# Sum of squares for the RMS norms moved from the Scalar engine to the Vector engine

A Trainium2 kernel in raw Bass, reviewed for correctness before it was run.

## The reference

~~~python
import jax, jax.numpy as jnp
from jax import lax
import numpy as np
D_MODEL = 1024
BATCH = 1
SEQ = 512
DEPTH = 1
DEC_BATCH = 1
DEC_SEQ = 64
PAST_LEN = 256
CHUNK = 64
HEAD_DIM = 64
A_HEADS = 8
A_KV_HEADS = 2
A_GROUP = A_HEADS // A_KV_HEADS
WINDOW = 128
WIN_CHUNKS = WINDOW // CHUNK
B_HEADS = 8
FOX_BLOCK = 128
ROPE_THETA = 10000.0
ATTN_SCALE = HEAD_DIM ** -0.5
A_Q = A_HEADS * HEAD_DIM
A_KV = A_KV_HEADS * HEAD_DIM
B_W = B_HEADS * HEAD_DIM
IN_COLS = A_Q + 2 * A_KV + 3 * B_W + B_HEADS + 2 * D_MODEL
PEER_HEADS = 8
N_SUBKEYS = 128
N_EXPERTS = N_SUBKEYS * N_SUBKEYS
PEER_TOPK = 16
PEER_KEY_DIM = 256
PEER_HALF = PEER_KEY_DIM // 2
PEER_BLOCK = 128
RMS_EPS = 1e-6
FGATE_BIAS_INIT = 3.0
kernel_name = 'hybrid_swa_fox_peer_stream_step'
def rms_norm(x, g):
    xf = x.astype(jnp.float32)
    y = xf * lax.rsqrt(jnp.mean(xf * xf, axis=-1, keepdims=True) + RMS_EPS)
    return (y * g.astype(jnp.float32)).astype(x.dtype)
def rope(x, pos):
    half = HEAD_DIM // 2
    inv_freq = ROPE_THETA ** (-jnp.arange(half, dtype=jnp.float32) / half)
    ang = pos.astype(jnp.float32)[:, None] * inv_freq[None, :]
    cos = jnp.cos(ang)[None, :, None, :]
    sin = jnp.sin(ang)[None, :, None, :]
    xf = x.astype(jnp.float32)
    x1, x2 = xf[..., :half], xf[..., half:]
    return jnp.concatenate([x1 * cos - x2 * sin, x2 * cos + x1 * sin], axis=-1).astype(x.dtype)
def project_in(h, w_in, b_fgate):
    B, T, _ = h.shape
    p = jnp.einsum('btd,dc->btc', h, w_in)
    o1 = A_Q
    o2 = o1 + A_KV
    o3 = o2 + A_KV
    o4 = o3 + B_W
    o5 = o4 + B_W
    o6 = o5 + B_W
    o7 = o6 + B_HEADS
    o8 = o7 + D_MODEL
    qa, ka, va, qb, kb, vb, fraw, ga, gb = jnp.split(p, [o1, o2, o3, o4, o5, o6, o7, o8], axis=-1)
    qa = qa.reshape(B, T, A_HEADS, HEAD_DIM)
    ka = ka.reshape(B, T, A_KV_HEADS, HEAD_DIM)
    va = va.reshape(B, T, A_KV_HEADS, HEAD_DIM)
    qb = qb.reshape(B, T, B_HEADS, HEAD_DIM)
    kb = kb.reshape(B, T, B_HEADS, HEAD_DIM)
    vb = vb.reshape(B, T, B_HEADS, HEAD_DIM)
    logf = jax.nn.log_sigmoid(fraw.astype(jnp.float32) + b_fgate.astype(jnp.float32))
    return qa, ka, va, qb, kb, vb, logf, ga, gb
def with_sink(logits, sink):
    sink = jnp.broadcast_to(sink.astype(jnp.float32), logits.shape[:-1] + (1,))
    p = jax.nn.softmax(jnp.concatenate([logits, sink], axis=-1), axis=-1)
    return p[..., :-1]
def swa_prompt(q, k, v, sinks):
    B, S = q.shape[0], q.shape[1]
    nc = S // CHUNK
    padw = ((0, 0), (WINDOW, 0), (0, 0), (0, 0))
    kp = jnp.pad(k, padw).reshape(B, nc + WIN_CHUNKS, CHUNK, A_KV_HEADS, HEAD_DIM)
    vp = jnp.pad(v, padw).reshape(B, nc + WIN_CHUNKS, CHUNK, A_KV_HEADS, HEAD_DIM)
    kband = jnp.concatenate([kp[:, i:i + nc] for i in range(WIN_CHUNKS + 1)], axis=2)
    vband = jnp.concatenate([vp[:, i:i + nc] for i in range(WIN_CHUNKS + 1)], axis=2)
    key_pos = jnp.arange(nc)[:, None] * CHUNK - WINDOW + jnp.arange((WIN_CHUNKS + 1) * CHUNK)[None, :]
    valid = (key_pos >= 0)[None, :, None, None, None, :]
    qg = q.reshape(B, nc, CHUNK, A_KV_HEADS, A_GROUP, HEAD_DIM)
    s = jnp.einsum('bcqkgd,bcskd->bckgqs', qg, kband, preferred_element_type=jnp.float32) * ATTN_SCALE
    s = jnp.where(valid, s, -jnp.inf)
    p = with_sink(s, sinks.reshape(1, 1, A_KV_HEADS, A_GROUP, 1, 1))
    o = jnp.einsum('bckgqs,bcskd->bcqkgd', p.astype(v.dtype), vband)
    return o.reshape(B, S, A_Q)
def swa_step(q, k_new, v_new, cache_k, cache_v, sinks):
    Bd, T = q.shape[0], q.shape[1]
    k = jnp.concatenate([cache_k.astype(k_new.dtype), k_new], axis=1)
    v = jnp.concatenate([cache_v.astype(v_new.dtype), v_new], axis=1)
    qg = q.reshape(Bd, T, A_KV_HEADS, A_GROUP, HEAD_DIM)
    s = jnp.einsum('btkgd,bskd->bkgts', qg, k, preferred_element_type=jnp.float32) * ATTN_SCALE
    p = with_sink(s, sinks.reshape(1, A_KV_HEADS, A_GROUP, 1, 1))
    o = jnp.einsum('bkgts,bskd->btkgd', p.astype(v.dtype), v).reshape(Bd, T, A_Q)
    return o, k[:, -WINDOW:], v[:, -WINDOW:]
def fox_prompt(q, k, v, logf):
    B, S = q.shape[0], q.shape[1]
    nb = S // FOX_BLOCK
    Ft = jnp.cumsum(logf, axis=1).transpose(0, 2, 1)
    qb = q.reshape(B, nb, FOX_BLOCK, B_HEADS, HEAD_DIM).transpose(1, 0, 2, 3, 4)
    Fqb = Ft.reshape(B, B_HEADS, nb, FOX_BLOCK).transpose(2, 0, 1, 3)
    kpos = jnp.arange(S)
    def block(args):
        i, qi, Fi = args
        s = jnp.einsum('bqhd,bshd->bhqs', qi, k, preferred_element_type=jnp.float32) * ATTN_SCALE
        s = s + Fi[..., None] - Ft[:, :, None, :]
        qpos = i * FOX_BLOCK + jnp.arange(FOX_BLOCK)
        s = jnp.where(kpos[None, :] <= qpos[:, None], s, -jnp.inf)
        p = jax.nn.softmax(s, axis=-1)
        return jnp.einsum('bhqs,bshd->bqhd', p.astype(v.dtype), v)
    o = lax.map(block, (jnp.arange(nb), qb, Fqb))
    return o.transpose(1, 0, 2, 3, 4).reshape(B, S, B_W)
def fox_step(q, k_new, v_new, logf_new, cache_k, cache_v, cache_logf):
    Bd, T = q.shape[0], q.shape[1]
    P = cache_k.shape[1]
    k = jnp.concatenate([cache_k.astype(k_new.dtype), k_new], axis=1)
    v = jnp.concatenate([cache_v.astype(v_new.dtype), v_new], axis=1)
    lf = jnp.concatenate([cache_logf.astype(jnp.float32), logf_new], axis=1)
    Ft = jnp.cumsum(lf, axis=1).transpose(0, 2, 1)
    Fq = Ft[:, :, P:]
    s = jnp.einsum('bthd,bshd->bhts', q, k, preferred_element_type=jnp.float32) * ATTN_SCALE
    s = s + Fq[..., None] - Ft[:, :, None, :]
    mask = jnp.arange(P + T)[None, :] <= (P + jnp.arange(T))[:, None]
    s = jnp.where(mask, s, -jnp.inf)
    p = jax.nn.softmax(s, axis=-1)
    o = jnp.einsum('bhts,bshd->bthd', p.astype(v.dtype), v)
    return o.reshape(Bd, T, B_W)
def merge_out(ya, yb, ga, gb, w_a_out, w_b_out, w_out):
    za = jnp.einsum('btc,cd->btd', ya, w_a_out)
    zb = jnp.einsum('btc,cd->btd', yb, w_b_out)
    mixed = jax.nn.sigmoid(ga) * za + jax.nn.sigmoid(gb) * zb
    return jnp.einsum('btd,de->bte', mixed, w_out)
def peer_ffn(h, w_pq, sub_keys, u, v):
    B, T, D = h.shape
    n = B * T
    x = h.reshape(n, D)
    q = jnp.einsum('nd,dk->nk', x, w_pq).reshape(n, PEER_HEADS, 2, PEER_HALF)
    s = jnp.einsum('nhpd,hpkd->nhpk', q, sub_keys, preferred_element_type=jnp.float32)
    s_top, i_top = lax.top_k(s, PEER_TOPK)
    cand = s_top[:, :, 0, :, None] + s_top[:, :, 1, None, :]
    cand_idx = i_top[:, :, 0, :, None] * N_SUBKEYS + i_top[:, :, 1, None, :]
    best, sel = lax.top_k(cand.reshape(n, PEER_HEADS, PEER_TOPK * PEER_TOPK), PEER_TOPK)
    expert = jnp.take_along_axis(cand_idx.reshape(n, PEER_HEADS, -1), sel, axis=-1)
    gate = jax.nn.softmax(best, axis=-1)
    expert = expert.reshape(n, PEER_HEADS * PEER_TOPK)
    gate = gate.reshape(n, PEER_HEADS * PEER_TOPK).astype(h.dtype)
    npad = (-n) % PEER_BLOCK
    xp = jnp.pad(x, ((0, npad), (0, 0))).reshape(-1, PEER_BLOCK, D)
    ep = jnp.pad(expert, ((0, npad), (0, 0))).reshape(-1, PEER_BLOCK, PEER_HEADS * PEER_TOPK)
    gp = jnp.pad(gate, ((0, npad), (0, 0))).reshape(-1, PEER_BLOCK, PEER_HEADS * PEER_TOPK)
    def block(args):
        xb, eb, gb = args
        a = jnp.einsum('nd,ned->ne', xb, jnp.take(u, eb, axis=0))
        act = jax.nn.gelu(a, approximate=False) * gb
        return jnp.einsum('ne,ned->nd', act, jnp.take(v, eb, axis=0))
    out = lax.map(block, (xp, ep, gp)).reshape(-1, D)[:n]
    return out.reshape(B, T, D)
def layer_prompt(x, g_mix, w_in, b_fgate, sinks, w_a_out, w_b_out, w_out, g_ffn, w_pq, sub_keys, u, v):
    S = x.shape[1]
    pos = jnp.arange(S, dtype=jnp.int32)
    h = rms_norm(x, g_mix)
    qa, ka, va, qb, kb, vb, logf, ga, gb = project_in(h, w_in, b_fgate)
    qa = rope(qa, pos)
    ka = rope(ka, pos)
    ya = swa_prompt(qa, ka, va, sinks)
    yb = fox_prompt(qb, kb, vb, logf)
    x = x + merge_out(ya, yb, ga, gb, w_a_out, w_b_out, w_out)
    x = x + peer_ffn(rms_norm(x, g_ffn), w_pq, sub_keys, u, v)
    return x, ka[:, -WINDOW:], va[:, -WINDOW:], kb, vb, logf
def layer_step(x, c_swa_k, c_swa_v, c_fox_k, c_fox_v, c_fox_logf, g_mix, w_in, b_fgate, sinks,
               w_a_out, w_b_out, w_out, g_ffn, w_pq, sub_keys, u, v):
    T = x.shape[1]
    P = c_fox_k.shape[1]
    pos = P + jnp.arange(T, dtype=jnp.int32)
    h = rms_norm(x, g_mix)
    qa, ka, va, qb, kb, vb, logf, ga, gb = project_in(h, w_in, b_fgate)
    qa = rope(qa, pos)
    ka = rope(ka, pos)
    ya, nk, nv = swa_step(qa, ka, va, c_swa_k, c_swa_v, sinks)
    yb = fox_step(qb, kb, vb, logf, c_fox_k, c_fox_v, c_fox_logf)
    x = x + merge_out(ya, yb, ga, gb, w_a_out, w_b_out, w_out)
    x = x + peer_ffn(rms_norm(x, g_ffn), w_pq, sub_keys, u, v)
    return x, nk, nv, kb, vb, logf
def setup_inputs(seed: int = 0) -> dict:
    key = jax.random.key(seed)
    ks = jax.random.split(key, 20)
    f32 = jnp.float32
    def nrm(k, shape, scale):
        return jax.random.normal(k, shape, f32) * scale
    swa_rows = min(WINDOW, PAST_LEN)
    return {
        'x_prompt': nrm(ks[0], (BATCH, SEQ, D_MODEL), 1.0),
        'x_sample': nrm(ks[1], (DEC_BATCH, DEC_SEQ, D_MODEL), 1.0),
        'cache_swa_k': nrm(ks[2], (DEPTH, DEC_BATCH, swa_rows, A_KV_HEADS, HEAD_DIM), 1.0),
        'cache_swa_v': nrm(ks[3], (DEPTH, DEC_BATCH, swa_rows, A_KV_HEADS, HEAD_DIM), 1.0),
        'cache_fox_k': nrm(ks[4], (DEPTH, DEC_BATCH, PAST_LEN, B_HEADS, HEAD_DIM), 1.0),
        'cache_fox_v': nrm(ks[5], (DEPTH, DEC_BATCH, PAST_LEN, B_HEADS, HEAD_DIM), 1.0),
        'cache_fox_logf': jax.nn.log_sigmoid(FGATE_BIAS_INIT + nrm(ks[6], (DEPTH, DEC_BATCH, PAST_LEN, B_HEADS), 0.5)),
        'g_mix': 1.0 + nrm(ks[7], (DEPTH, D_MODEL), 0.02),
        'w_in': nrm(ks[8], (DEPTH, D_MODEL, IN_COLS), D_MODEL ** -0.5),
        'b_fgate': FGATE_BIAS_INIT + nrm(ks[9], (DEPTH, B_HEADS), 0.1),
        'sinks': nrm(ks[10], (DEPTH, A_HEADS), 0.5),
        'w_a_out': nrm(ks[11], (DEPTH, A_Q, D_MODEL), A_Q ** -0.5),
        'w_b_out': nrm(ks[12], (DEPTH, B_W, D_MODEL), B_W ** -0.5),
        'w_out': nrm(ks[13], (DEPTH, D_MODEL, D_MODEL), D_MODEL ** -0.5),
        'g_ffn': 1.0 + nrm(ks[14], (DEPTH, D_MODEL), 0.02),
        'w_pq': nrm(ks[15], (DEPTH, D_MODEL, PEER_HEADS * PEER_KEY_DIM), D_MODEL ** -0.5),
        'peer_sub_keys': nrm(ks[16], (DEPTH, PEER_HEADS, 2, N_SUBKEYS, PEER_HALF), PEER_HALF ** -0.5),
        'peer_u': nrm(ks[17], (DEPTH, N_EXPERTS, D_MODEL), D_MODEL ** -0.5),
        'peer_v': nrm(ks[18], (DEPTH, N_EXPERTS, D_MODEL), 0.2),
        'g_final': 1.0 + nrm(ks[19], (D_MODEL,), 0.02),
    }
def reference(x_prompt, x_sample, cache_swa_k, cache_swa_v, cache_fox_k, cache_fox_v, cache_fox_logf,
              g_mix, w_in, b_fgate, sinks, w_a_out, w_b_out, w_out, g_ffn, w_pq, peer_sub_keys,
              peer_u, peer_v, g_final):
    xp, xs = x_prompt, x_sample
    p_swa_k, p_swa_v, p_fox_k, p_fox_v, p_fox_lf = [], [], [], [], []
    s_swa_k, s_swa_v, s_fox_k, s_fox_v, s_fox_lf = [], [], [], [], []
    for l in range(DEPTH):
        xp, a, b, c, d, e = layer_prompt(xp, g_mix[l], w_in[l], b_fgate[l], sinks[l], w_a_out[l], w_b_out[l],
                                         w_out[l], g_ffn[l], w_pq[l], peer_sub_keys[l], peer_u[l], peer_v[l])
        p_swa_k.append(a); p_swa_v.append(b); p_fox_k.append(c); p_fox_v.append(d); p_fox_lf.append(e)
        xs, a, b, c, d, e = layer_step(xs, cache_swa_k[l], cache_swa_v[l], cache_fox_k[l], cache_fox_v[l],
                                       cache_fox_logf[l], g_mix[l], w_in[l], b_fgate[l], sinks[l], w_a_out[l],
                                       w_b_out[l], w_out[l], g_ffn[l], w_pq[l], peer_sub_keys[l], peer_u[l], peer_v[l])
        s_swa_k.append(a); s_swa_v.append(b); s_fox_k.append(c); s_fox_v.append(d); s_fox_lf.append(e)
    y_prompt = rms_norm(xp, g_final)
    y_sample = rms_norm(xs, g_final)
    return (y_prompt, y_sample,
            jnp.stack(p_swa_k), jnp.stack(p_swa_v), jnp.stack(p_fox_k), jnp.stack(p_fox_v), jnp.stack(p_fox_lf),
            jnp.stack(s_swa_k), jnp.stack(s_swa_v), jnp.stack(s_fox_k), jnp.stack(s_fox_v), jnp.stack(s_fox_lf))
_drawn_inputs = setup_inputs
def setup_inputs(seed=0):
    import zlib
    import numpy as np
    out = dict(_drawn_inputs(seed))
    spreads = {}
    factors = {'cache_fox_logf': 44.352, 'g_mix': 2.846, 'sinks': 64.0, 'g_ffn': 11.28, 'g_final': 7.998}
    for name, (base, spread) in spreads.items():
        noise = np.random.default_rng([zlib.crc32(name.encode()), seed]).standard_normal(out[name].shape)
        drawn = base * np.exp(spread * noise) if base else spread * noise
        out[name] = __import__('jax').numpy.asarray(drawn.astype(out[name].dtype))
    for name, factor in factors.items():
        out[name] = (out[name] * factor).astype(out[name].dtype)
    return out
~~~

## The kernel before

This version passed the check below.

Parts that the change does not touch are left out, as marked.

~~~python
from contextlib import ExitStack
import numpy as np
import concourse.bass as bass
from concourse import mybir
ALU = mybir.AluOpType
ACT = mybir.ActivationFunctionType
AX_X = mybir.AxisListType.X
F32 = mybir.dt.float32
U32 = mybir.dt.uint32
P = 128
D = 1024
KC = D // P
SEQ, DEC, PAST = 512, 64, 256
HD = 64
HEADS = 8
KV = 2
GRP = HEADS // KV
WINDOW = 128
SCALE = HD ** -0.5
EPS = 1e-6
MASKED = -1e30
REPLACED = -3e38
TILES = 5
ROWS = [P, P, P, P, DEC]
PART = {"A": (0, 1), "B": (2, 3, 4)}
TOKENS = {"A": 256, "B": 320}
TOPK = 16
NSUB = 128
GROUP = TOPK
RING = 8
DIAGS = 4
GROUPS_A = 2 * HEADS
GROUPS_SAMPLE = GROUPS_A + HEADS
GROUPS_LAST = GROUPS_SAMPLE + HEADS // 2
GROUPS = GROUPS_LAST + HEADS
UNROLLED, UNROLLED_SV = 24, GROUPS_LAST + 2
RATE_A, RATE_B = 1.75, 1.26
ATTENTION_COST, SELECT_COST = 1.0, 0.75
VECTOR_SLOTS, VECTOR_SLOTS_LATE, VECTOR_SLOTS_LAST = (2, 5, 7, 11, 13), (7, 15), (1, 4, 7, 10, 12, 14)
NORM_TILES = (0, 1, 2, 3, 4, 0, 1, 2, 3, 4, 0, 1, 2, 4, 3)
PROJ = [("qa", 0), ("qa", 1), ("kv", 0), ("qb", 0), ("qb", 1), ("kb", 0), ("kb", 1), ("vb", 0), ("vb", 1)]
PC = 256
STAGED = ("qa", "kv", "qb", "kb")
STAGES = 4
OUTPUTS_STORED = 2 + 2 + TILES + 2
BANKS = 4
TRI = 896
C_IDENT, C_CAUSAL, C_FOLD, C_COS, C_SIN, C_IOTA, C_END = 0, 128, 256, 512, 672, 832, 848
def part_of(t):
    return "A" if t in PART["A"] else "B"
def column_of(t):
    return P * (t - PART[part_of(t)][0])
def group_place(g):
    if g < GROUPS_A:
        return g % 2, g // 2
# ... lines 56 to 62 left out
def slots_of_pe(g):
    return [j for j in range(GROUP) if j not in slots_of_dve(g)]
def dve_before(g):
    return sum(len(slots_of_dve(i)) for i in range(g))
def pe_before(g):
# ... lines 68 to 91 left out
def output_items(part):
    out, waiting = [], []
    for q in range(4):
        for t in PART[part]:
            out.append((("wout", part, q, t), KC * 256 * 4 / 2400))
            if q == 3:
                out.append((("norm", 5 + t), 0.0))
                out += waiting
                waiting = [(("nt", 5 + t), 2.0)]
    return out + waiting
def project_items(part):
# ... lines 103 to 106 left out
    for n, (c, half) in enumerate(PROJ):
        for t in PART[part]:
# ... lines 109 to 113 left out
            last = half == 1 or c == "kv"
            waiting = (c, t) if last and c in STAGED else None
    early, late = out[:first], out[first:]
    for n, items in sorted(once.items(), reverse=True):
# ... lines 118 to 214 left out
def layer(nc, x_prompt, x_sample, w_proj, w_forget, w_merge, w_out, w_pq, sub_keys,
# ... lines 216 to 245 left out
    with ExitStack() as ctx:
        def sb(name, shape, dt=F32):
            return ctx.enter_context(nc.sbuf_tensor(name, shape, dt))
        def sem(name):
            return ctx.enter_context(nc.semaphore(name))
# ... lines 251 to 289 left out
        small = sb("small", [P, 4])
        experts = sb("experts", [P, GROUPS * GROUP], U32)
        gates = sb("gates", [P, GROUPS * GROUP])
        work = sb("work", [P, 1536])
        probs, probsT, y_rows = work[:, 0:512], work[:, 512:1024], work[:, 1024:1536]
# ... lines 295 to 299 left out
        fold = const[:, C_FOLD:C_FOLD + 2 * P].rearrange("p (w n) -> p w n", w=2)
        cos = const[:, C_COS:C_COS + 160].rearrange("p (t n) -> p t n", t=TILES)
        sin = const[:, C_SIN:C_SIN + 160].rearrange("p (t n) -> p t n", t=TILES)
        iota = const[:, C_IOTA:C_IOTA + TOPK]
        g_row = sb("g_row", [P, D])
        negF = sb("negF", [HEADS, SEQ])
        negF_s = sb("negF_s", [HEADS, PAST + DEC])
        bias_f = sb("bias_f", [P, HEADS])
        sink = sb("sink", [P, HEADS])
        neg_sink = sb("neg_sink", [P, HEADS])
        raw_f = sb("raw_f", [P, TILES, HEADS])
        f_tmp = sb("f_tmp", [P, 6, TILES * HEADS])
        logf = sb("logf", [P, TILES, HEADS])
        cache_f = sb("cache_f", [P, 2, HEADS])
        negm = sb("negm", [P, 2, HEADS])
        lsum = sb("lsum", [P, 2, HEADS])
        sink_e = sb("sink_e", [P, 2, HEADS])
        rinv = sb("rinv", [P, HEADS])
        stat = sb("stat", [P, 4, 15])
        diag = sb("diag", [P, DIAGS, P])
        dots_sb = sb("dots_sb", [P, 2, GROUP])
        gelu_sb = sb("gelu_sb", [P, 2, GROUP])
        weights_sb = sb("weights_sb", [P, 2, GROUP])
        idx_u = sb("idx_u", [P, 2, GROUP], U32)
        idx_v = sb("idx_v", [P, 2, GROUP], U32)
        scratch = v_ring[:].rearrange("p a d -> p (a d)")
        x_tmp = scratch[:, 0:2048].rearrange("p (t d) -> p t d", d=D)
        h_tmp = scratch[:, 2048:4096].rearrange("p (t d) -> p t d", d=D)
        tri = scratch[:, 4096:4096 + TRI]
        w_f = scratch[:, 4096 + TRI:4096 + TRI + KC * HEADS].rearrange("p (k n) -> p k n", k=KC)
        bank = [ctx.enter_context(nc.psum_tensor(f"bank{i}", [P, 512], F32)) for i in range(BANKS)]
        summed = [[ctx.enter_context(nc.psum_tensor(f"summed{a}{b}", [P, 512], F32)) for b in range(2)]
                  for a in range(2)]
        bank_full = [sem(f"bank_full{i}") for i in range(BANKS)]
        bank_used = [sem(f"bank_used{i}") for i in range(BANKS)]
        const_loaded = sem("const_loaded")
        x_tmp_loaded = [sem(f"x_tmp_loaded{i}") for i in range(2)]
        cache_loaded = sem("cache_loaded")
        keys_loaded = sem("keys_loaded")
        g_loaded = sem("g_loaded")
        w_loaded = [sem(f"w_loaded{i}") for i in range(3)]
        x_loaded = sem("x_loaded")
        squares_summed = sem("squares_summed")
        mean_ready = sem("mean_ready")
        root_ready = sem("root_ready")
        normed = sem("normed")
        roped = sem("roped")
        stage_stored = [sem(f"stage_stored{i}") for i in range(STAGES)]
        logf_step = sem("logf_step")
        rowmax_ready = sem("rowmax_ready")
        y_ready = sem("y_ready")
        mixed_ready = sem("mixed_ready")
        best_ready = sem("best_ready")
        exp_ready = sem("exp_ready")
        selected = sem("selected")
        vector_chain = sem("vector_chain")
        outputs_stored = sem("outputs_stored")
        y_stored = sem("y_stored")
        idx_copied = sem("idx_copied")
        paced = sem("paced")
        paced_scalar = sem("paced_scalar")
        u_landed = [sem(f"u_landed{i}") for i in range(RING)]
        v_landed = [sem(f"v_landed{i}") for i in range(RING)]
        u_free = sem("u_free")
        v_free = sem("v_free")
        v_taken = sem("v_taken")
        gelu_ready = sem("gelu_ready")
        weights_ready = sem("weights_ready")
        diag_ready = sem("diag_ready")
        collected = sem("collected")
        def bank_of(job):
            return bank[jobs[job] % BANKS]
        def full(eng, job):
            n = jobs[job]
            eng.wait_ge(bank_full[n % BANKS], n // BANKS + 1)
        def used(eng, job):
            n = jobs[job]
            eng.wait_ge(bank_used[n % BANKS], n // BANKS + 1)
        def release(job):
            return bank_used[jobs[job] % BANKS]
        def piece_ap(w):
            n = slot_of[pieces[w]]
            return w_ring[:, n, :] if n < 2 else vb[:].rearrange("p t d -> p (t d)")[:, 0:2048]
        def x_of(t):
            return x_part[part_of(t)][:, t - PART[part_of(t)][0], :]
        def h2_of(t):
            return h2[part_of(t)][:, t - PART[part_of(t)][0], :]
        def key_span(t, br):
            if br == "swa":
# ... lines 389 to 395 left out
        def group_x(g):
            return x_of(group_place(g)[0])
        def group_h(g):
            return h2_of(group_place(g)[0])
        def stage_stores(c, t):
            return int(c == "kb" or (c == "kv" and t >= 3))
# ... lines 402 to 406 left out
        def _(sp):
            def load_x_tmp(t):
                if t >= 2:
                    sp.wait_ge(normed, t - 1)
                src = x_prompt[P * t:P * t + P, :] if t < 4 else x_sample
                sp.dma_start(x_tmp[0:ROWS[t], t % 2, :], src).then_inc(x_tmp_loaded[t % 2], 16)
            def load_piece(n):
                kind, part, i = by_number[n]
                former = [m for m in range(n) if slot_of[m] == slot_of[n]]
                if former:
                    full(sp, last_job[by_number[former[-1]]])
                elif slot_of[n] == 2:
                    full(sp, ("values",) + units("B")[-1])
                    sp.wait_ge(outputs_stored, 16 * OUTPUTS_STORED)
                src = {"proj": w_proj, "merge": w_merge, "wout": w_out, "query": w_pq}[kind][i]
                sp.dma_start(piece_ap(by_number[n])[:, 0:src.shape[1]], src).then_inc(w_loaded[slot_of[n]], 16)
            load_x_tmp(0)
# ... lines 424 to 440 left out
            for n, w in enumerate(by_number):
# ... lines 442 to 449 left out
                if w[0] == "wout" and i == (0 if part == "A" else 1):
                    used(sp, ("gate", part, KC - 1, 3))
                    for t in PART[part]:
                        if t < 4:
                            sp.dma_start(x_of(t), x_prompt[P * t:P * t + P, :]).then_inc(x_loaded, 16)
                        else:
                            for half in range(2):
                                sp.dma_start(x_of(t)[DEC * half:DEC * half + DEC, :], x_sample).then_inc(x_loaded, 16)
                if w == ("query", "B", 0):
                    sp.wait_ge(normed, 10)
                    sp.dma_start(g_row[:], g_final.partition_broadcast(P)).then_inc(g_loaded, 16)
            for n in range(10, 15):
                t = NORM_TILES[n]
                sp.wait_ge(normed, n + 1)
                dst = y_prompt[P * t:P * t + P, :] if t < 4 else y_sample
                sp.dma_start(dst, h2_of(t)[0:ROWS[t], :]).then_inc(y_stored, 16)
            sp.wait_ge(y_stored, 16 * TILES)
        @block.gpsimd
        def _(pool):
# ... lines 469 to 482 left out
            def gather_v(g, par, j, looped=False):
                if looped:
                    pool.wait_ge(v_free, pe_before(g) + (j + 1 - RING))
                elif g * GROUP + j >= RING:
# ... lines 487 to 489 left out
                    else:
                        pool.wait_ge(v_taken, dve_before(g0) + slots_of_dve(g0).index(j0) + 1)
                gather(peer_v, v_ring, v_landed, idx_v[:, par, :], j, looped)
            for g in range(UNROLLED):
# ... lines 494 to 497 left out
                for j in range(GROUP):
                    gather_u(g, g % 2, j)
                    if g:
                        gather_v(g - 1, (g - 1) % 2, j)
            pool.wait_ge(selected, GROUPS)
            with pool.Fori(0, (GROUPS - UNROLLED) // 2) as p:
                for par in range(2):
# ... lines 505 to 515 left out
        def _(pe):
# ... lines 517 to 660 left out
            def attention(item):
                _, part, v = item
                us = units(part)
                if v < len(us):
# ... lines 665 to 668 left out
                    if v == 0:
                        for pt in PART[part]:
                            for cc in ("qa", "kv"):
                                used(pe, ("tr", cc, pt))
                    if v == len(us) // 2:
                        for pt in PART[part]:
                            for cc in ("qb", "kb"):
                                used(pe, ("tr", cc, pt))
                            for piece in (7, 8):
                                used(pe, ("proj", piece, pt))
                        used(pe, ("cumulate", 1))
                    job = ("scores", t, br, h)
                    ps = take_bank(job)
# ... lines 682 to 693 left out
                if 0 <= v - 1 < len(us):
                    t, br, h = us[v - 1]
                    r = ROWS[t]
                    job = ("pt", t, br, h)
                    used(pe, ("scores", t, br, h))
                    ps = take_bank(job)
                    for b, (kn, _v) in enumerate(key_span(t, br)[2]):
# ... lines 701 to 703 left out
                if 0 <= v - 2 < len(us):
                    t, br, h = us[v - 2]
                    r = ROWS[t]
                    job = ("values", t, br, h)
                    used(pe, ("pt", t, br, h))
                    ps = take_bank(job)
                    blocks = key_span(t, br)[2]
                    col = HD * (h // GRP if br == "swa" else h)
                    for b, (kn, values) in enumerate(blocks):
                        mm = nc.tensor.matmul(ps[0:r, 0:HD], probsT[0:kn, P * b:P * b + r],
                                              values[:, col:col + HD], start=(b == 0), stop=(b == len(blocks) - 1))
                    done(mm, job)
            def expert_sum(g, par, j):
                mine = slots_of_pe(g) if isinstance(g, int) else range(GROUP)
                if j not in mine:
                    return
                n = mine.index(j)
                if n == 0:
                    pe.wait_ge(collected, g + 1)
                pe.wait_ge(diag_ready, pe_before(g) + (n + 1))
                pe.wait_ge(v_landed[j % RING], g * (2 * 16) + 16 * (j // RING + 1))
                for c in range(2):
                    mm = nc.tensor.matmul(summed[par][c][:], diag[:, diag_slot(g, n), :],
                                          v_ring[:, j % RING, 512 * c:512 * c + 512],
                                          start=(n == 0), stop=(j == mine[-1]))
                mm.then_inc(v_free, 1)
            pe.wait_ge(const_loaded, 16)
            for item in before:
                front(item)
            for s in range(UNROLLED):
                for j in range(GROUP):
                    if s:
                        expert_sum(s - 1, (s - 1) % 2, j)
                    for item in slots.get((s, j), ()):
                        front(item)
            with pe.Fori(0, (GROUPS - UNROLLED) // 2) as p:
                for par in range(2):
                    for j in range(GROUP):
                        expert_sum(p * 2 + (UNROLLED - 1 + par), 1 - par, j)
            for j in range(GROUP):
                expert_sum(GROUPS - 1, 1, j)
        @block.scalar
        def _(act):
            def copy_out(job, dst, src, scale=1.0):
                nc.scalar.activation(dst, src, ACT.Copy, scale=scale).then_inc(release(job), 1)
            def front(item):
                kind = item[0]
                if kind == "norm":
                    n = item[1]
                    t = NORM_TILES[n]
                    r = ROWS[t] if n < 5 else P
                    if n < 5:
                        act.wait_ge(x_tmp_loaded[t % 2], 16 * (t // 2 + 1))
                        if n >= 2:
                            full(act, ("nt", n - 2, 1))
                        src, dst = x_tmp[0:r, t % 2, :], h_tmp[0:r, t % 2, :]
                    else:
                        if n < 10:
                            used(act, ("wout", part_of(t), 3, t))
                        else:
                            last = [g for g in range(GROUPS) if group_place(g)[0] == t][-1]
                            act.wait_ge(collected, 2 + last + 1)
                            act.wait_ge(v_taken, dve_before(last + 1))
                        src, dst = x_of(t), h2_of(t)
                    nc.scalar.activation(dst, src, ACT.Square, accum_out=stat[0:r, 0, n:n + 1]).then_inc(
                        squares_summed, 1)
                    act.wait_ge(mean_ready, n + 1)
                    nc.scalar.activation(stat[0:r, 2, n:n + 1], stat[0:r, 1, n:n + 1], ACT.Sqrt).then_inc(
                        root_ready, 1)
                elif kind == "nt":
                    n = item[1]
                    t = n % 5
                    c = column_of(t)
                    for half in range(2):
                        job = ("nt", n, half)
                        full(act, job)
                        src = bank_of(job)[:].rearrange("p (b n) -> p b n", b=4)[:, :, 0:ROWS[t]]
                        copy_out(job, hT[part_of(t)][:, 4 * half:4 * half + 4, c:c + ROWS[t]], src)
                elif kind == "proj":
                    _, n, t = item
                    c, half = PROJ[n]
                    r = ROWS[t]
                    if c == "vb":
                        full(act, item)
                        copy_out(item, vb[0:r, t, PC * half:PC * half + PC], bank_of(item)[0:r, 0:PC])
                        if half:
                            used(act, item)
                            dst = p_fox_v[P * t:P * t + P, :] if t < 4 else s_fox_v
                            act.dma_start(dst, vb[0:r, t, :]).then_inc(outputs_stored, 16)
                elif kind == "tr":
                    _, c, t = item
                    r = ROWS[t]
                    b = staged_number[(c, t)] % STAGES
                    full(act, item)
                    if c == "kb":
                        dst = p_fox_k[P * t:P * t + P, :] if t < 4 else s_fox_k
                        act.dma_start(dst, stage[0:r, b, :]).then_inc(stage_stored[b], 16)
                    if c == "kv" and t >= 3:
                        dst = p_swa_k if t == 3 else s_swa_k[WINDOW - DEC:WINDOW, :]
                        act.dma_start(dst, stage[0:r, b, 0:P]).then_inc(stage_stored[b], 16)
                        used(act, ("proj", 2, t))
                        dst = p_swa_v if t == 3 else s_swa_v[WINDOW - DEC:WINDOW, :]
                        act.dma_start(dst, va[0:r, t, :]).then_inc(outputs_stored, 16)
                    src = bank_of(item)[:].rearrange("p (b n) -> p b n", b=4)[:, :, 0:r]
                    if c in ("qa", "qb"):
                        first = 4 * (c == "qb")
                        copy_out(item, qT[part_of(t)][:, first:first + 4, column_of(t):column_of(t) + r], src, SCALE)
                    elif c == "kv":
                        dst = kaT[:, P * t:P * t + P] if t < 4 else kaT_s[:, WINDOW:WINDOW + DEC]
# ... lines 813 to 825 left out
                elif kind == "att":
# ... lines 827 to 830 left out
                    if v < len(us):
# ... lines 832 to 840 left out
                        if v > 0:
                            full(act, ("pt",) + us[v - 1])
                        nc.scalar.activation(probs[0:r, 0:n], bank_of(job)[0:r, 0:n], ACT.Exp, bias=bias,
                                             accum_out=lsum[0:r, b % 2, h:h + 1]).then_inc(release(job), 1)
                    if 0 <= v - 1 < len(us):
                        t, br, h = us[v - 1]
                        job = ("pt", t, br, h)
                        full(act, job)
                        if v - 2 >= 0:
                            full(act, ("values",) + us[v - 2])
                        blocks = key_span(t, br)[2]
                        whole = [b for b in blocks if b[0] == P]
# ... lines 853 to 867 left out
                elif kind == "gate" and item[3] < 2:
                    _, part, m, w4 = item
                    n = TOKENS[part]
                    full(act, item)
                    if m > 0 or w4 == 1:
                        former = (m - 1, w4 + 2) if m else (KC - 1, 2)
                        used(act, ("gate", part) + former)
                    nc.scalar.activation(gate_sig[:, 0:n], bank_of(item)[:, 0:n], ACT.Sigmoid).then_inc(
                        release(item), 1)
                elif kind == "query":
                    _, part, h, p2 = item
                    full(act, item)
                    if part == "B":
                        dst = q_even[:, p2, :] if h % 2 == 0 else q_odd[:, p2, DEC:P]
                        nc.scalar.activation(dst, bank_of(item)[:, 256:320], ACT.Copy)
                    copy_out(item, qp[:, h % 2, p2, :], bank_of(item)[:, 0:256])
                elif kind == "even":
                    n = paired.index(GROUPS_SAMPLE + item[1])
                    if n:
                        act.wait_ge(selected, select_number[paired[n - 1]] + 1)
                    full(act, item)
                    copy_out(item, s_pair[0:DEC, :], bank_of(item)[0:DEC, 0:2 * NSUB])
                elif kind == "score":
                    g = item[1]
                    full(act, item)
                    if group_place(g)[0] == 4:
                        copy_out(item, s_pair[DEC:P, :], bank_of(item)[DEC:P, 0:2 * NSUB])
                    else:
# ... lines 896 to 899 left out
                elif kind == "weights":
                    act.wait_ge(best_ready, select_number[item[1]] + 1)
                    nc.scalar.activation(best_e[:], best[:], ACT.Exp, bias=small[:, 0:1],
                                         accum_out=small[:, 1:2]).then_inc(exp_ready, 1)
            def gelu(g, par):
                act.wait_ge(u_free, g * GROUP + (RING + GROUP))
                nc.scalar.activation(gelu_sb[:, par, :], dots_sb[:, par, :], ACT.Gelu).then_inc(gelu_ready, 1)
            def diagonal(g, par, n):
                fold_of = int(isinstance(g, int) and group_place(g)[0] == 4)
                if n == 0:
                    act.wait_ge(weights_ready, g + 1)
# ... lines 911 to 917 left out
            act.wait_ge(const_loaded, 16)
            for item in before:
                front(item)
            for s in range(UNROLLED_SV):
                made = 0
                if s:
                    gelu(s - 1, (s - 1) % 2)
                for j in range(GROUP):
                    while s and made < len(slots_of_pe(s - 1)) and slots_of_pe(s - 1)[made] < j + DIAGS - 1:
                        diagonal(s - 1, (s - 1) % 2, made)
                        made += 1
                    for item in slots.get((s, j), ()):
                        front(item)
            with act.Fori(0, (GROUPS - UNROLLED_SV) // 2) as p:
                for par in range(2):
                    g = p * 2 + (UNROLLED_SV - 1 + par)
                    gelu(g, 1 - par)
                    for n in range(GROUP):
                        diagonal(g, 1 - par, n)
            gelu(GROUPS - 1, 1)
            for n in range(len(slots_of_pe(GROUPS - 1))):
                diagonal(GROUPS - 1, 1, n)
            front(("norm", 14))
            act.wait_ge(outputs_stored, 16 * OUTPUTS_STORED)
            for b in range(STAGES):
                act.wait_ge(stage_stored[b], stores_of_stage(b))
        @block.vector
        def _(dve):
            chain = [0]
            def step(ins):
                chain[0] += 1
                ins.then_inc(vector_chain, 1)
                return chain[0]
            def behind(n):
                dve.wait_ge(vector_chain, n)
            def front(item):
                kind = item[0]
                if kind == "norm":
                    n = item[1]
                    t = NORM_TILES[n]
                    r = ROWS[t] if n < 5 else P
                    src, dst = (x_tmp[0:r, t % 2, :], h_tmp[0:r, t % 2, :]) if n < 5 else (x_of(t), h2_of(t))
                    dve.wait_ge(squares_summed, n + 1)
                    nc.vector.tensor_scalar(stat[0:r, 1, n:n + 1], stat[0:r, 0, n:n + 1], 1.0 / D, EPS,
                                            ALU.mult, ALU.add).then_inc(mean_ready, 1)
                    dve.wait_ge(root_ready, n + 1)
                    mean, inv, tmp = (stat[0:r, i, n:n + 1] for i in (1, 3, 2))
                    behind(step(nc.vector.reciprocal(inv, tmp)))
                    behind(step(nc.vector.scalar_tensor_tensor(tmp, inv, inv, mean, ALU.mult, ALU.mult)))
                    behind(step(nc.vector.tensor_scalar(tmp, tmp, -0.5, 1.5, ALU.mult, ALU.add)))
                    behind(step(nc.vector.tensor_tensor(inv, inv, tmp, ALU.mult)))
                    dve.wait_ge(g_loaded, 16 * (n // 5 + 1))
                    nc.vector.scalar_tensor_tensor(dst, src, stat[0:r, 3, n:n + 1], g_row[0:r, :],
                                                   ALU.mult, ALU.mult).then_inc(normed, 1)
                elif kind == "proj":
                    project(item)
                elif kind == "forget":
                    t = item[1]
                    full(dve, item)
                    nc.vector.tensor_copy(raw_f[0:ROWS[t], t, :], bank_of(item)[0:ROWS[t], 0:HEADS]).then_inc(
                        release(item), 1)
                elif kind == "logf":
                    z, na, e, u, ln, w = (f_tmp[:, i, :] for i in range(6))
                    z3 = z.rearrange("p (t h) -> p t h", t=TILES)
                    dve.wait_ge(cache_loaded, 16 * 9)
                    used(dve, ("forget", TILES - 1))
                    behind(step(nc.vector.tensor_tensor(z3, raw_f[:], bias_f[:].unsqueeze(1).broadcast_to(
                        [P, TILES, HEADS]), ALU.add)))
                    nc.vector.scalar_tensor_tensor(na, z, -1.0, z, ALU.mult, ALU.min).then_inc(logf_step, 1)
                    dve.wait_ge(logf_step, 2)
                    nc.vector.tensor_scalar(u, e, 1.0, None, ALU.add).then_inc(logf_step, 1)
                    dve.wait_ge(logf_step, 4)
                    behind(step(nc.vector.tensor_scalar(w, u, 1.0, None, ALU.is_equal)))
                    step(nc.vector.tensor_tensor(ln, ln, w, ALU.add))
                    behind(step(nc.vector.scalar_tensor_tensor(w, u, -1.0, w, ALU.add, ALU.add)))
                    behind(step(nc.vector.reciprocal(u, w)))
                    behind(step(nc.vector.tensor_tensor(ln, ln, u, ALU.mult)))
                    behind(step(nc.vector.tensor_tensor(ln, ln, e, ALU.mult)))
                    nc.vector.scalar_tensor_tensor(logf[:].rearrange("p t h -> p (t h)"), z, 0.0, ln,
                                                   ALU.min, ALU.subtract).then_inc(logf_step, 1)
                elif kind == "cumulate":
                    for i, dst in ((0, negF), (1, negF_s)):
                        job = ("cumulate", i)
                        full(dve, job)
                        nc.vector.tensor_scalar(dst[:], bank_of(job)[0:HEADS, 0:dst.shape[1]], -1.0, None,
                                                ALU.mult).then_inc(release(job), 1)
                elif kind == "att":
                    attention(item)
                elif kind == "divide":
                    _, t, br = item
                    r = ROWS[t]
                    b = branch_number(t, br) % 2
                    used(dve, ("values", t, br, HEADS - 1))
                    if br == "swa":
                        behind(step(nc.vector.tensor_tensor(lsum[0:r, b, :], lsum[0:r, b, :], sink_e[0:r, b, :],
# ... lines 1013 to 1015 left out
                    nc.vector.tensor_tensor(yv, yv, rinv[0:r, :].unsqueeze(2).broadcast_to([r, HEADS, HD]),
                                            ALU.mult).then_inc(y_ready, 1)
                elif kind == "gate" and item[3] >= 2:
                    _, part, m, w4 = item
                    n = TOKENS[part]
                    full(dve, item)
                    if m == 0 and w4 == 2:
                        upto = len(STAGED) * (2 if part == "A" else TILES)
                        for b in range(STAGES):
                            if stores_of_stage(b, upto):
                                dve.wait_ge(stage_stored[b], stores_of_stage(b, upto))
                    used(dve, ("gate", part, m, w4 - 2))
                    ps = bank_of(item)
                    if w4 == 2:
                        if part == "B":
                            nc.vector.tensor_tensor(mixed[:, m, 320:384], ps[:, 256:320], gate_sig[:, 256:320],
                                                    ALU.mult).then_inc(mixed_ready, 1)
                        nc.vector.tensor_tensor(mixed[:, m, 0:n], ps[:, 0:n], gate_sig[:, 0:n],
                                                ALU.mult).then_inc(release(item), 1)
                    else:
                        ready = m if part == "A" else 2 * KC + 2 * m
                        if ready:
                            dve.wait_ge(mixed_ready, ready)
                        nc.vector.tensor_tensor(gate_tmp[:, 0:n], ps[:, 0:n], gate_sig[:, 0:n],
                                                ALU.mult).then_inc(release(item), 1)
                        used(dve, item)
                        if part == "B":
                            nc.vector.tensor_tensor(mixed[:, m, 320:384], mixed[:, m, 320:384], gate_tmp[:, 256:320],
                                                    ALU.add).then_inc(mixed_ready, 1)
                        nc.vector.tensor_tensor(mixed[:, m, 0:n], mixed[:, m, 0:n], gate_tmp[:, 0:n],
                                                ALU.add).then_inc(mixed_ready, 1)
                elif kind == "wout":
                    _, part, q, t = item
                    full(dve, item)
                    dve.wait_ge(x_loaded, 16 * (2 if part == "A" else 6))
                    xv = x_of(t)[:, 256 * q:256 * q + 256]
                    nc.vector.tensor_tensor(xv, xv, bank_of(item)[:, 0:256], ALU.add).then_inc(release(item), 1)
                elif kind in ("halves", "sums", "places", "weights"):
                    select(kind, item[1])
            def project(item):
# ... lines 1056 to 1082 left out
                nc.vector.tensor_tensor(halves(rope_c), halves(ps), table(cos), ALU.mult)
                nc.vector.tensor_tensor(halves(rope_s), halves(ps), table(sin), ALU.mult).then_inc(release(item), 1)
                used(dve, item)
                cv, sv = (a[0:r, 0:w].rearrange("p (i d) -> p i d", d=HD) for a in (rope_c, rope_s))
# ... lines 1087 to 1130 left out
            def select(part, g):
# ... lines 1132 to 1154 left out
                elif part == "sums":
# ... lines 1156 to 1163 left out
                    behind(step(nc.vector.max(best[:, 8:16], flat)))
                    nc.vector.tensor_scalar(small[:, 0:1], best[:, 0:1], -1.0, None, ALU.mult).then_inc(best_ready, 1)
                    step(nc.vector.max_index(place_u[:, 0, 8:16], best[:, 8:16], flat))
                elif part == "places":
# ... lines 1168 to 1182 left out
                else:
                    dve.wait_ge(exp_ready, select_number[g] + 1)
                    behind(step(nc.vector.reciprocal(small[:, 2:3], small[:, 1:2])))
                    nc.vector.tensor_scalar(gates[:, cols], best_e[:], small[:, 2:3], None, ALU.mult).then_inc(
                        selected, 1)
            def dot(g, par, j, h_rows):
                dve.wait_ge(u_landed[j % RING], g * (2 * 16) + 16 * (j // RING + 1))
                u = u_ring[:, j % RING, :]
                nc.vector.scalar_tensor_tensor(u, u, 1.0, h_rows, ALU.mult, ALU.mult,
                                               accum_out=dots_sb[:, par, j:j + 1]).then_inc(u_free, 1)
            def weigh(g, par):
                dve.wait_ge(gelu_ready, g + 1)
                nc.vector.tensor_tensor(weights_sb[:, par, :], gelu_sb[:, par, :],
                                        gates[:, bass.ds(g * GROUP, GROUP)], ALU.mult).then_inc(weights_ready, 1)
            def collect(g, par, rows):
                dve.wait_ge(v_free, pe_before(g + 1))
                dve.wait_ge(collected, g + 2)
                if isinstance(g, int):
                    early = len([j for j in slots_of_dve(g + 1) if j <= 8]) if g + 1 < GROUPS_A else 0
                    dve.wait_ge(v_taken, dve_before(g + 1) + early)
                for c in range(2):
                    o = rows[:, 512 * c:512 * c + 512]
                    ins = nc.vector.tensor_tensor(o, o, summed[par][c][:], ALU.add)
                ins.then_inc(collected, 1)
            def add_rows(g, j, rows):
                n = dve_before(g) + slots_of_dve(g).index(j)
                dve.wait_ge(weights_ready, g + 1)
                dve.wait_ge(v_landed[j % RING], g * (2 * 16) + 16 * (j // RING + 1))
                before_collect = j <= 8 and 0 < g < GROUPS - 1
                dve.wait_ge(collected, 2 + g - before_collect)
                if n:
                    dve.wait_ge(v_taken, n)
                nc.vector.scalar_tensor_tensor(rows, v_ring[:, j % RING, :], weights_sb[:, g % 2, j:j + 1], rows,
                                               ALU.mult, ALU.add).then_inc(v_taken, 1)
            step(nc.vector.memset(q_odd[:], 0.0))
            step(nc.vector.memset(raw_f[:], 0.0))
# ... lines 1219 to 1267 left out
def kernel(x_prompt, x_sample, cache_swa_k, cache_swa_v, cache_fox_k, cache_fox_v, cache_fox_logf, g_mix, w_in,
# ... lines 1269 to 1301 left out
    args = [nc.dram_tensor(k, v.shape, mybir.dt.from_np(v.dtype), kind="ExternalInput").ap()
            for k, v in arrays.items()]
    args += [nc.dram_tensor(f"out_{i}", s, F32, kind="ExternalOutput").ap() for i, s in enumerate(outs)]
# ... lines 1305 to 1311 left out
~~~

## The change

All fifteen RMS norms used a Square activation on the Scalar engine to get the row sum of squares, then handed it to the Vector engine through `squares_summed`. The new version forms the sum on the Vector engine with one `scalar_tensor_tensor` that multiplies the row by itself and writes `accum_out`. The waits that guarded the Square move to the Vector engine, and `squares_summed` goes. The Scalar engine keeps only the square root, which saves a hand-off per norm and a full-width Scalar pass.

~~~diff
--- before.py
+++ after.py
@@ -338,9 +338,8 @@
         keys_loaded = sem("keys_loaded")
         g_loaded = sem("g_loaded")
         w_loaded = [sem(f"w_loaded{i}") for i in range(3)]
         x_loaded = sem("x_loaded")
-        squares_summed = sem("squares_summed")
         mean_ready = sem("mean_ready")
         root_ready = sem("root_ready")
         normed = sem("normed")
         roped = sem("roped")
@@ -749,25 +748,9 @@
             def front(item):
                 kind = item[0]
                 if kind == "norm":
                     n = item[1]
-                    t = NORM_TILES[n]
-                    r = ROWS[t] if n < 5 else P
-                    if n < 5:
-                        act.wait_ge(x_tmp_loaded[t % 2], 16 * (t // 2 + 1))
-                        if n >= 2:
-                            full(act, ("nt", n - 2, 1))
-                        src, dst = x_tmp[0:r, t % 2, :], h_tmp[0:r, t % 2, :]
-                    else:
-                        if n < 10:
-                            used(act, ("wout", part_of(t), 3, t))
-                        else:
-                            last = [g for g in range(GROUPS) if group_place(g)[0] == t][-1]
-                            act.wait_ge(collected, 2 + last + 1)
-                            act.wait_ge(v_taken, dve_before(last + 1))
-                        src, dst = x_of(t), h2_of(t)
-                    nc.scalar.activation(dst, src, ACT.Square, accum_out=stat[0:r, 0, n:n + 1]).then_inc(
-                        squares_summed, 1)
+                    r = ROWS[NORM_TILES[n]] if n < 5 else P
                     act.wait_ge(mean_ready, n + 1)
                     nc.scalar.activation(stat[0:r, 2, n:n + 1], stat[0:r, 1, n:n + 1], ACT.Sqrt).then_inc(
                         root_ready, 1)
                 elif kind == "nt":
@@ -956,9 +939,20 @@
                     n = item[1]
                     t = NORM_TILES[n]
                     r = ROWS[t] if n < 5 else P
                     src, dst = (x_tmp[0:r, t % 2, :], h_tmp[0:r, t % 2, :]) if n < 5 else (x_of(t), h2_of(t))
-                    dve.wait_ge(squares_summed, n + 1)
+                    if n < 5:
+                        dve.wait_ge(x_tmp_loaded[t % 2], 16 * (t // 2 + 1))
+                        if n >= 2:
+                            full(dve, ("nt", n - 2, 1))
+                    elif n < 10:
+                        used(dve, ("wout", part_of(t), 3, t))
+                    else:
+                        last = [g for g in range(GROUPS) if group_place(g)[0] == t][-1]
+                        dve.wait_ge(collected, 2 + last + 1)
+                        dve.wait_ge(v_taken, dve_before(last + 1))
+                    behind(step(nc.vector.scalar_tensor_tensor(dst, src, 1.0, src, ALU.mult, ALU.mult,
+                                                               accum_out=stat[0:r, 0, n:n + 1])))
                     nc.vector.tensor_scalar(stat[0:r, 1, n:n + 1], stat[0:r, 0, n:n + 1], 1.0 / D, EPS,
                                             ALU.mult, ALU.add).then_inc(mean_ready, 1)
                     dve.wait_ge(root_ready, n + 1)
                     mean, inv, tmp = (stat[0:r, i, n:n + 1] for i in (1, 3, 2))
~~~

## The check

The check is the build for the chip, then a run in the instruction-level simulator with its race detector on. The run must end, and the outputs must be finite and agree with the reference within bounds. The ways it can end:

A. it passes
B. a data race: two accesses to the same memory (SBUF, PSUM or DRAM) that nothing orders, a PSUM bank conflict among them
C. a semaphore race: a wait that different increments can meet, or an increment or clear that is not ordered with a wait and can change what the wait sees
D. deadlock or hang: instructions wait on each other for ever, whether the build finds the cycle, the simulator stops, or the run times out
E. NaN or inf turns up in an output or on the way
F. wrong values: finite, but they differ from the reference by more than the check allows
G. a read of memory that was never written or still holds another tile's data, or an access out of bounds
H. the build refuses the kernel: no space, an operand or instruction that the hardware rules do not allow, or a check of the builder such as low-precision accumulation
I. the chip stops the program with an error

## The review, before the run

**Dependency graph.** The Vector engine used to wait for `squares_summed` at this point of its program. The Scalar engine raised it only after the waits on `x_tmp_loaded`, `full(... ("nt", n - 2, 1))`, `used(... ("wout", ...))`, `collected` and `v_taken`. Each wait now on the Vector engine was therefore already implied at the same place, so no new cycle can form.

**Waits on its own semaphores.** The Vector engine raises `collected` in `collect`, `v_taken` in `add_rows`, and the `wout` release itself. A wait placed ahead of its own increment would hang. The old program would have hung there too, through the Scalar engine, and it passed.
- The last groups of tiles 0, 1, 2, 4, 3 are 14, 15, 23, 27, 35.
- The `collected` targets are 17, 18, 26, 30, 38. `collect(g)` waits for g + 2 and leaves g + 3, which matches.
- `output_items` puts `("norm", 5 + t)` after `("wout", part, 3, t)`.

**Ordering the Scalar engine had.** It now learns of those events through `mean_ready`, which the Vector engine raises after passing them. Nothing later on that engine loses its ordering after those events.

**Ordering the Vector engine had.** It meets the Scalar clock at `root_ready` instead of `squares_summed`. Before that it only reads `src` and writes `dst`, `stat[..., 0, n]` and `stat[..., 1, n]`.
- `h_tmp`, n < 5: the earlier reader of a slot is the PE transpose of n − 2, and `full(dve, ("nt", n - 2, 1))` covers both halves because PE runs in order.
- `x_tmp`: the DMA is awaited with `16 * (t // 2 + 1)`. The refill waits on `normed`, which follows both Vector reads.
- `x_of(t)`, n = 5..9: the last add releases its bank and `used(dve, ...)` waits for it. Adds q = 0..2 precede it on the same engine.
- `x_of(t)`, n ≥ 10: `collected` covers both 512-column adds, and `v_taken` covers every `add_rows`.
- `h2_of(t)`, n ≥ 10: its dot readers ran earlier on the same engine, ahead of the `collect` whose increment the `collected` wait covers. The PE transposes of `h2` fed score jobs whose results `select` consumed long before.

**Same-engine hazards.** The Trainium skill's Vector engine page warns that a [P,1] statistic read by the next instruction is stale without a semaphore. Here `behind(step(...))` stands between the accumulator write and the `tensor_scalar` that reads it. The same wait orders the squares written to `dst` before the normalised row overwrites it.

**Semaphores.** `x_tmp_loaded[0]` is raised for tile 2 only after `normed` reaches 1, which follows the wait for tile 0. These two increments cannot be confused. Bank jobs are serialised by `bank_full` and `bank_used`, so the thresholds are unambiguous. `vector_chain` gains one step per norm. Norm 14 follows the loop, and the Python counter stays in step provided no `step` is traced inside a `Fori`.

**Operands and initialisation.** `dot` already uses the same instruction form with `accum_out` and scalar 1.0, and overwrites its accumulator cell each time. Both inputs are the same SBUF slice, so they share a start quadrant. For n = 4 all operands use 64 rows. For later norms tile 4 has both halves loaded, so 128 rows are defined.

**Numerics.** Products and sums stay in fp32, and the mean, root and Newton step are untouched. Summation rounding may differ, which could matter for a near-tied top-k choice.

**Least trusted place.** The early write to `h2_of(t)` at n = 5..9 comes before `root_ready`, and the allocation of `h2` is not shown. If it shares storage with an attention buffer, PE readers are still ordered by `full(dve, wout)`. Scalar writers are ordered by the PE jobs that consumed their data. Only a Scalar access that PE never followed could race, and no visible line shows one. A hidden remaining use of `squares_summed` would stop the build; none appears.

Chances: A 91%, B 3%, C 1%, D 1.5%, E 0.5%, F 1%, G 0.5%, H 1%, I 0.5%.

Forecast: A

## The result

The version passed the check.

## Which parts matter

Each of these was run through the same check:

- the change without its part at lines 342 to 342 (from `squares_summed = sem("squares_summed")`) of the kernel before: passed the check

## Why

The run shows only that the whole change passes. What follows on orderings is by reading, with no run that isolates a wait.

**The same waits at the same point.** The Vector engine formerly stopped at `dve.wait_ge(squares_summed, n + 1)`, which the Scalar engine raised only after its own waits. Those waits now stand on the Vector engine in that place. The Scalar engine still stops at `act.wait_ge(mean_ready, n + 1)`, which comes after them, so it does not pass the norm ahead of them. The Vector engine did lose one ordering: until `root_ready` it no longer knows that the Scalar engine has reached the norm, so it can write `dst` while earlier Scalar work is unfinished.

**Waits on its own counters.** For n ≥ 10 the Vector engine waits on `collected` and `v_taken`, which it raises itself. `collect(g)` waits for g + 2 and then adds one, leaving g + 3. The norm asks for `2 + last + 1`, the same number.
- For tile 0 `last` is 14 and the target is 17. For tile 1 it is 15 and 18.
- The holder, `collect(last)`, must therefore precede the norm in Vector program order. The old version needed the same order through the Scalar engine and passed, so the order holds.
- Placing such a norm before its last `collect` would make the Vector engine wait for an increment further down its own stream, a hang (not run).

**The accumulator cell.** `stat[0:r, 0, n:n + 1]` is written by `accum_out` and read by the next Vector instruction. `behind(step(...))` puts a `vector_chain` wait between them, where `squares_summed` used to stand. The Trainium skill's page "VectorE: DVE Perf Modes" says program order on the same engine does not make such a read safe. Without that wait the mean could come from a stale sum, or the race detector could object (not run).

**The discarded squares.** They go to `dst`, which the normalised row later overwrites. The same `vector_chain` wait orders the two writes, and the final stores wait with `sp.wait_ge(normed, n + 1)`; the waits of the other consumers are in lines left out.
- In the first five norms `h_tmp` has two slots. `full(dve, ("nt", n - 2, 1))` keeps the squares off a slot whose transpose is still running.
- `x_tmp` is awaited with `16 * (t // 2 + 1)`: 16 for tiles 0 and 1, 32 for 2 and 3, 48 for 4. The refill waits for `normed` at `t - 1`.

**The residual rows.** For n = 5 to 9, `used(dve, ("wout", part_of(t), 3, t))` covers the last residual add, and the earlier quarters precede it on the same engine. For n ≥ 10 the two counters cover `collect` and `add_rows`.

**Values.** The formula is unchanged: the row times itself, summed, then `1.0 / D` and `EPS`. `dot` already used the instruction form with scalar 1.0 and a reused accumulator cell.

**The part left out.** With the declaration of `squares_summed` kept, the check also passed. Deleting it is cleanup, since nothing waits on it or raises it any more.

The evidence does not settle which transplanted waits are strictly needed, how much numerical margin remains, or whether the change is faster.

## On a chip

The pass leaves speed open: the Trainium skill's page "SBUF — State Buffer" says a Vector instruction with two SBUF inputs contends with a GpSimd instruction that reads SBUF, and the new squares instruction is of that kind. It also leaves open whether the chip's summation rounding for `accum_out` could tip a nearly tied top-k choice; nothing shown measures that.

## The review in hindsight

The forecast was right. The deciding step was its first: each wait moved to the Vector engine "was therefore already implied at the same place". That closes the deadlock question, including the waits on the engine's own `collected` and `v_taken`, because the old code would have hung in the same position. The second deciding step was finding `behind(step(...))` between the accumulator write and its reader.

Two details went further than the printed lines. The last groups 23, 27 and 35 for tiles 2, 4 and 3 follow from the names and values of the constants, since `group_place` is printed only for g below `GROUPS_A`. "Norm 14 follows the loop" is printed for the Scalar engine alone. Neither carries the verdict, since the argument of equal position covers both.

The place named as least trusted, the early write to `h2_of(t)`, keeps the explicit waits that the old Square had before it wrote the same `dst`. The old Square also followed every earlier Scalar instruction in program order, and the new write does not wait for those, so it can come earlier. The review did ask which Scalar accesses might no longer be ordered, and no race was reported.

## What to carry to other kernels

When work moves from one engine to another, carry its waits along and compare what each engine has waited for at that point before and after; if the hand-off semaphore already implied those waits at the same place, they add no new cycle. Check separately the earlier instructions of the old engine: the hand-off ordered those too, and the moved waits may not. Check every moved wait on a counter that the new engine itself raises: the increment must come earlier in its program. Where the hand-off also separated a producer from its reader, put a semaphore wait in its place, since program order on one engine does not by itself make such a read safe.
